# A change to a kernel

A Trainium2 kernel in Tile for eight cores. Each change is traced through the code before it is run; then its result is given, and at the end why.

## The inputs

From the reference program:

~~~python
D_MODEL = 1024
BATCH = 1
SEQ = 1024
DEPTH = 1
DEC_BATCH = 1
DEC_SEQ = 256
PAST_LEN = 128
GRID_W = 64
D_MIX = D_MODEL
NA_HEADS = 8
NA_HEAD_DIM = D_MIX // 2 // NA_HEADS
NA_KH = 8
NA_KW = 16
DIFF_HEADS = 4
DIFF_HALF_DIM = D_MIX // 2 // DIFF_HEADS // 2
DIFF_V_DIM = 2 * DIFF_HALF_DIM
W_NA = NA_HEADS * NA_HEAD_DIM
W_DIFF = DIFF_HEADS * DIFF_V_DIM
D_IN = 3 * W_NA + 3 * W_DIFF
Q_BLOCK = 128
T5_BUCKETS = 32
T5_MAX_DIST = 128
N_EXPERTS = 16
CAPACITY_FACTOR = 2
D_EXPERT = 2816
EPS = 1e-6
kernel_name = 'hymba_na_diff_ec_encoder'
_drawn_inputs = setup_float32
def setup_float32(seed: int = 0) -> dict:
    key = jax.random.key(0)
    ks = jax.random.split(key, 20)
    f32 = jnp.float32
    nrm = lambda k, shape, s: (jax.random.normal(k, shape, f32) * s)
    return {
        'x_prompt': nrm(ks[0], (BATCH, SEQ, D_MODEL), 1.0),
        'x_sample': nrm(ks[1], (DEC_BATCH, DEC_SEQ, D_MODEL), 1.0),
        'mix_norm_w': 1.0 + nrm(ks[2], (DEPTH, D_MODEL), 0.02),
        'w_in': nrm(ks[3], (DEPTH, D_MODEL, D_IN), D_MODEL ** -0.5),
        'na_rpb': nrm(ks[4], (DEPTH, NA_HEADS, 2 * NA_KH - 1, 2 * NA_KW - 1), 0.2),
        'na_norm_w': 1.0 + nrm(ks[5], (DEPTH, NA_HEAD_DIM), 0.02),
        't5_table': nrm(ks[6], (T5_BUCKETS, DIFF_HEADS), 0.2),
        'lambda_q1': nrm(ks[7], (DEPTH, DIFF_HALF_DIM), 0.1),
        'lambda_k1': nrm(ks[8], (DEPTH, DIFF_HALF_DIM), 0.1),
        'lambda_q2': nrm(ks[9], (DEPTH, DIFF_HALF_DIM), 0.1),
        'lambda_k2': nrm(ks[10], (DEPTH, DIFF_HALF_DIM), 0.1),
        'subln_w': 1.0 + nrm(ks[11], (DEPTH, DIFF_V_DIM), 0.02),
        'w_out': nrm(ks[12], (DEPTH, D_MIX, D_MODEL), D_MIX ** -0.5),
        'ffn_norm_w': 1.0 + nrm(ks[13], (DEPTH, D_MODEL), 0.02),
        'w_router': nrm(ks[14], (DEPTH, D_MODEL, N_EXPERTS), D_MODEL ** -0.5),
        'w_gate': nrm(ks[15], (DEPTH, N_EXPERTS, D_MODEL, D_EXPERT), D_MODEL ** -0.5),
        'w_up': nrm(ks[16], (DEPTH, N_EXPERTS, D_MODEL, D_EXPERT), D_MODEL ** -0.5),
        'w_down': nrm(ks[17], (DEPTH, N_EXPERTS, D_EXPERT, D_MODEL), D_EXPERT ** -0.5),
        'final_norm_w': 1.0 + nrm(ks[18], (D_MODEL,), 0.02),
    }
def setup_float32(seed=0):
    import zlib
    import numpy as np
    out = dict(_drawn_inputs(seed))
    spreads = {}
    factors = {'na_norm_w': 3.61,
     'lambda_k1': 189.248,
     'lambda_q2': 6.619,
     'lambda_k2': 8.0,
     'subln_w': 5.106,
     'ffn_norm_w': 4.322,
     'final_norm_w': 24.401,
     'lambda_q1': 64.0}
    for name, (base, spread) in spreads.items():
        noise = np.random.default_rng([zlib.crc32(name.encode()), seed]).standard_normal(out[name].shape)
        drawn = base * np.exp(spread * noise) if base else spread * noise
        out[name] = __import__('jax').numpy.asarray(drawn.astype(out[name].dtype))
    for name, factor in factors.items():
        out[name] = (out[name] * factor).astype(out[name].dtype)
    return out
def setup_inputs():
    return {k: jnp.asarray(v).astype(jnp.bfloat16) for k, v in setup_float32(0).items()}
~~~

## The kernel

This version passes the check below. Parts that the changes do not touch are left out, as marked.

~~~python
import math
from contextlib import ExitStack
import ml_dtypes
import numpy as np
import concourse.bass as bass
from concourse import masks, mybir
from concourse.libnrt import PhysicalAddress
from concourse.replica_groups import get_dma_mask_from_physical, logical_to_physical_core_id
DT = mybir.dt
F32, BF16 = DT.float32, DT.bfloat16
ENG = mybir.EngineType
ACTF = mybir.ActivationFunctionType
ALU = mybir.AluOpType
AX = mybir.AxisListType
PSUM = bass.MemoryType.PSUM
DRAM = bass.MemoryType.DRAM
D = 1024
NT = 10
KC = 8
EPS = 1e-6
FF = 2816
NF = FF // 128
LAM_INIT = 0.8 - 0.6 * math.exp(-0.3 * 0)
NEG = -1e30
TW = 2048
N1, N2, N3 = 13, 9, 2
NA = (N1 + N2) // 2
GROUPS = [list(range(8))]
def input_shard_spec():
    eight = ("core_a", "core_b", "hbm")
    return {
        "na_rpb": (None, eight, None, None),
        "t5_table": (None, ("core_a", "core_b")),
        "w_gate": (None, eight, None, None),
        "w_up": (None, eight, None, None),
        "w_down": (None, eight, None, None),
    }
def _t5_onehot():
    rel = np.arange(-TW // 2 - 128, TW // 2)
    n = np.abs(rel)
    max_exact = 8
    with np.errstate(divide="ignore"):
        large = max_exact + (
            np.log(np.maximum(n, 1).astype(np.float32) / np.float32(max_exact)).astype(np.float32)
            / np.float32(math.log(128 / max_exact)) * np.float32(8)
        ).astype(np.int32)
    large = np.minimum(large, 15)
    bucket = np.where(rel > 0, 16, 0) + np.where(n < max_exact, n, large)
    return (np.arange(32)[:, None] == bucket[None, :]).astype(ml_dtypes.bfloat16)
def _na_colmask():
    c = np.arange(64)
    cs = np.clip(c - 8, 0, 48)
    ok = (c[None, :] >= cs[:, None]) & (c[None, :] < cs[:, None] + 16)
    m = np.where(ok, 0.0, NEG).astype(ml_dtypes.bfloat16)
    return np.ascontiguousarray(np.concatenate([m, m], 0)[::-1])
DBG = None
def kernel(tc, ins, outs):
    nc = tc.nc
    def dbg(name, ap):
        if DBG is not None and name in DBG:
            nc.sync.dma_start(out=DBG[name], in_=ap)
    V, S, G, PE = nc.vector, nc.scalar, nc.gpsimd, nc.tensor
    pid = nc.sync.partition_id()
    es = ExitStack()
    with es:
        enter = es.enter_context
        cst = enter(tc.tile_pool(name="cst", bufs=1))
        ps = enter(tc.tile_pool(name="ps", bufs=2, space=PSUM))
        dram = enter(tc.tile_pool(name="dram", bufs=1, space=DRAM))
        def psA(shape=(128, 1024), dt=F32):
            return ps.tile(list(shape), dt, name="pA", tag="A")
        def psB(shape=(128, 512), dt=F32):
            return ps.tile(list(shape), dt, name="pB", tag="B")
        def psC(shape=(128, 512), dt=F32):
            return ps.tile(list(shape), dt, name="pC", tag="C")
        rot = [0]
        def copy_any(out, in_):
            rot[0] += 1
            if rot[0] % 2:
                V.tensor_copy(out, in_)
            else:
                S.copy(out, in_)
        s_ms = ExitStack()
        s_ms.enter_context(tc.manual_schedule(engines={ENG.PE, ENG.Activation, ENG.DVE, ENG.Pool}))
        idf = cst.tile([128, 128], F32, name="idf")
        masks.make_identity(nc, idf[:])
        idb = cst.tile([128, 128], BF16, name="idb")
        V.tensor_copy(idb[:], idf[:])
        ones = cst.tile([128, 128], F32, name="ones")
        V.memset(ones[:], 1.0)
        onesb = cst.tile([128, 1], BF16, name="onesb")
        V.memset(onesb[:], 1.0)
        zerob = cst.tile([128, 16], BF16, name="zerob")
        V.memset(zerob[:], 0.0)
        mhalf = cst.tile([128, 16], F32, name="mhalf")
        V.memset(mhalf[:], -0.5)
        def rsqrt_mean(out, ss, n):
            G.tensor_scalar(out, ss, 1.0 / n, EPS, op0=ALU.mult, op1=ALU.add)
            p, f = out.shape[0], out.shape[1]
            G.tensor_tensor(out, out, mhalf[:p, :f], op=ALU.pow)
        def exchange(pairs, **pattern):
            with tc.collective(replica_groups=GROUPS, shared_outs=[o[:] for o, _ in pairs], sems=1) as cc:
                (recv,) = cc.sems
                inc = 0
                for o, i in pairs:
                    inc += cc.remote_dma_broadcast_einops(o[:], i if isinstance(i, bass.AP) else i[:], remote_sem=recv, **pattern)
                cc.wait_inc(recv, inc, acquire=[o[:] for o, _ in pairs])
        def a2a(*pairs):
            exchange(pairs, rearrange="R p S f -> S p R f")
        def gather(*pairs):
            exchange(pairs, repeat="R p f -> S p R f")
        def to_first(cc, recv, dst, src):
            for arm in tc.SwitchCoreId([ENG.Pool]):
                rank = arm.logical % 8
                phys = [logical_to_physical_core_id(arm.logical - rank + r, arm.pa.node_id) for r in range(8)]
                routes = [get_dma_mask_from_physical(p, phys[0]) for p in phys]
                to = PhysicalAddress.from_phys(phys[0], node_id=arm.pa.node_id)
                cc.remote_dma(dst[:, rank, :], src, remote_sem=recv, pid=to.pnc, routing_id=to.rid, dma_engine_mask=routes[rank])
                if rank == 0:
                    cc.wait_inc(recv, sum(m.bit_count() for m in routes), acquire=[dst[:]])
        fwb = cst.tile([128, D], BF16, name="fwb")
        iota = cst.tile([128, 128], BF16, name="iota")
        x2n = cst.tile([128, D], F32, name="x2n")
        x2s = cst.tile([32, D], F32, name="x2s")
        xe = [cst.tile([128, KC, 160], BF16, name=f"xe{e}") for e in range(2)]
        gix = cst.tile([128, 4], F32, name="gix")
        gsl = gix[:, 0::2]
        where = cst.tile([128, 8, 2], BF16, name="where")
        gss = cst.tile([32, 2], F32, name="gss")
        selT = cst.tile([128, 16, 128], BF16, name="selT")
        rowns = cst.tile([32, 8, 2], F32, name="rowns")
        selTs = cst.tile([128, 2, 2, 32], BF16, name="selTs")
        s_early = ExitStack()
        early = s_early.enter_context(tc.tile_pool(name="early", bufs=1))
        wo = early.tile([128, KC, D], BF16, name="wo")
        ffb = early.tile([128, D], BF16, name="ffb")
        wr = early.tile([128, KC, 16], F32, name="wr")
        sub8 = early.tile([128, 128], F32, name="sub8")
        nlam = early.tile([128, 1], F32, name="nlam")
        nw = early.tile([128, 64], BF16, name="nw")
        xo = early.tile([128, D], BF16, name="xo")
        xos = early.tile([32, D], BF16, name="xos")
        low = cst.tile([128, 128], BF16, name="low")
        sel6 = cst.tile([6, 2, 128], BF16, name="sel6")
# ... lines 145 to 147 left out
        rcvn = early.tile([128, 8, 64], F32, name="rcvn")
        rcvd = early.tile([128, 8, 128], F32, name="rcvd")
        s_att = ExitStack()
        s_p1 = ExitStack()
        att = s_att.enter_context(tc.tile_pool(name="att", bufs=1))
        sndn = att.tile([128, 8, 64], F32, name="sndn")
        sndd = att.tile([128, 8, 128], F32, name="sndd")
        QA = att.tile([128, 1280], BF16, name="QA")
        QD = att.tile([128, 1280], BF16, name="QD")
        KA = att.tile([128, 1280], BF16, name="KA")
        KD = att.tile([128, 1280], BF16, name="KD")
        KL = att.tile([128, 1280], BF16, name="KL")
        QZ = att.tile([128, 1280], BF16, name="QZ")
        G.memset(QZ[0:64, :], 0.0)
        VH = att.tile([128, NT, 192], BF16, name="VH")
        VL = att.tile([128, NT, 192], BF16, name="VL")
        td = att.tile([128, TW], BF16, name="td")
        tbe = att.tile([128, 15, 64], BF16, name="tbe")
        tbi = att.tile([128, 15, 64], BF16, name="tbi")
        onat = att.tile([128, NT, 64], F32, name="onat")
        sq = att.tile([128, NT, 64], F32, name="sq")
        snds = att.tile([128, 2, 192], F32, name="snds")
        p1 = s_p1.enter_context(tc.tile_pool(name="p1", bufs=1, side="right"))
        s_x, s_tb, s_t1 = ExitStack(), ExitStack(), ExitStack()
        xxp = s_x.enter_context(tc.tile_pool(name="xxp", bufs=1, side="right"))
        tb = s_tb.enter_context(tc.tile_pool(name="tb", bufs=1, side="right"))
        t1 = s_t1.enter_context(tc.tile_pool(name="t1", bufs=1, side="right"))
        xp = ins["x_prompt"][0].rearrange("(t p) d -> p t d", p=128)
        xs = ins["x_sample"][0].rearrange("(t p) d -> p t d", p=128)
        xx = {}
        def load_x(t2):
            xx[t2] = xxp.tile([128, 2, D], BF16, name="xx", tag="xx", bufs=5)
            nc.sync.dma_start(out=xx[t2][:], in_=xp[:, t2:t2 + 2, :] if t2 < 8 else xs)
        w = t1.tile([128, KC, 7, 64], BF16, name="w")
        mixw = p1.tile([128, KC], F32, name="mixw")
        mixb = p1.tile([128, KC], BF16, name="mixb")
        nc.sync.dma_start(out=mixb[:], in_=ins["mix_norm_w"][0].rearrange("(k p) -> p k", p=128), allow_slow_non_contiguous=True)
        load_x(8)
        win = ins["w_in"][0].rearrange("(k p) e -> p k e", p=128)
        def load_w(k0):
            for j in range(5):
                base = (0, 1536, 512, 2048, 1024)[j]
                nc.sync.dma_start(out=w[:, k0:k0 + 4, j, :], in_=win[:, k0:k0 + 4, bass.ds(pid * 64 + base, 64)])
            nc.sync.dma_start(out=w[:, k0:k0 + 4, 5:7, :].rearrange("p k b c -> p k (b c)"), in_=win[:, k0:k0 + 4, bass.ds((pid // 2) * 128 + 2560, 128)])
        load_w(0)
        t5c = t1.tile([32, 1], BF16, name="t5c")
        nc.sync.dma_start(out=t5c[:], in_=ins["t5_table"][:, :], allow_slow_non_contiguous=True)
        oh = t1.tile([32, TW + 128], BF16, name="oh")
        nc.sync.dma_start(out=oh[:], in_=nc.inline_tensor(_t5_onehot(), name="t5oh")[:, :])
        load_w(4)
        pad = t1.tile([17, 128], BF16, name="pad")
# ... lines 199 to 201 left out
        padd = dram.tile([17, 128], BF16, name="padd")
# ... lines 203 to 205 left out
        tbr = tb.tile([128, 15, 64], BF16, name="tbr")
        for h in range(2):
            nc.sync.dma_start(out=tbr[h * 64:(h + 1) * 64], in_=bass.AP(pb.tensor, pb.offset + h * 128, [[1, 64], [128, 15], [1, 64]]))
        cm = tb.tile([128, 64], BF16, name="cm")
        nc.sync.dma_start(out=cm[:], in_=nc.inline_tensor(_na_colmask(), name="nacm")[:, :])
        trow = t1.tile([1, TW + 128], BF16, name="trow")
        trd = dram.tile([1, TW + 128], BF16, name="trd")
        tdr = tb.tile([128, TW], BF16, name="tdr")
        wh = p1.tile([128, KC, 448], BF16, name="wh")
        wl = p1.tile([128, KC, 448], BF16, name="wl")
        def scale_w(k0):
            for k in range(k0, k0 + 4):
                wk = w[:, k].rearrange("p b c -> p (b c)")
                S.activation(wh[:, k, :], wk, ACTF.Copy, scale=mixw[:, k:k + 1])
                V.scalar_tensor_tensor(wl[:, k, :], wk, mixw[:, k:k + 1], wh[:, k, :], op0=ALU.mult, op1=ALU.subtract)
        ss = p1.tile([128, 10], F32, name="ss")
        rstd = p1.tile([128, 10], F32, name="rstd")
        xT = p1.tile([128, KC, 1280], BF16, name="xT")
        def stats(t2):
            for t in (t2, t2 + 1):
                xt = xx[t2][:, t - t2, :]
                j = xxp.tile([128, D], BF16, name="junka")
                pt = psA([128, 1024], BF16)
                for k in range(KC):
                    PE.transpose(pt[:, k * 128:(k + 1) * 128], xt[:, k * 128:(k + 1) * 128], idb[:])
                S.activation(j[:], xt, ACTF.Square, accum_out=ss[:, t:t + 1])
                V.tensor_copy(xT[:, :, t * 128:(t + 1) * 128], pt[:].rearrange("p (k f) -> p k f", k=KC))
                yield
        V.tensor_copy(mixw[:], mixb[:])
        for _ in stats(8):
            pass
        rsqrt_mean(rstd[:, 8:10], ss[:, 8:10], D)
        def spread_rstd(t0, t1_):
            n = (t1_ - t0) * 128
            dg = p1.tile([128, 4, 128], F32, name="dg", tag="dg", bufs=1)
            rb = p1.tile([128, 512], F32, name="rb", tag="rb", bufs=2)
            for t in range(t0, t1_):
                V.tensor_scalar(dg[:, t - t0, :], idf[:], rstd[:, t:t + 1], None, op0=ALU.mult)
            yield
            pr = psA()
            PE.matmul(pr[:, :n], ones[:], dg[:].rearrange("p t f -> p (t f)")[:, :n], start=True, stop=True)
            S.copy(rb[:, :n], pr[:, :n])
            rbs.append(rb)
            yield
        rbs = []
        pts = []
        for i in range(0, TW + 128, 512):
            n = min(512, TW + 128 - i)
            pt = (psB, psC, psB, psC, psA)[i // 512]()
            PE.matmul(pt[:1, :n], t5c[:], oh[:, i:i + n], start=True, stop=True)
            pts.append((i, n, pt))
        for _ in spread_rstd(8, 10):
            pass
        scale_w(0)
        scale_w(4)
        load_x(4)
        load_x(6)
        for i, n, pt in pts:
            (S.copy if n > 128 else V.tensor_copy)(trow[:, i:i + n], pt[:1, :n])
        nc.sync.dma_start(out=trd[:], in_=trow[:])
        base = trd[:, :]
        nc.sync.dma_start(out=tdr[:], in_=bass.AP(base.tensor, base.offset + 1, [[1, 128], [1, TW]]))
        lam = early.tile([1, 4, 64], BF16, name="lam")
# ... lines 269 to 271 left out
        subw = early.tile([128, 128], BF16, name="subw")
        nc.sync.dma_start(out=subw[:], in_=ins["subln_w"][:, :].to_broadcast([128, 128]))
        ffc = early.tile([128, KC], BF16, name="ffc")
        nc.sync.dma_start(out=ffc[:], in_=ins["ffn_norm_w"][0].rearrange("(k p) -> p k", p=128), allow_slow_non_contiguous=True)
        wrb = early.tile([128, KC, 16], BF16, name="wrb")
        nc.sync.dma_start(out=wrb[:], in_=ins["w_router"][0].rearrange("(k p) e -> p k e", p=128))
# ... lines 278 to 282 left out
        jb = tb.tile([128, 128], BF16, name="jb")
        G.memset(jb[:], 0.0)
        G.affine_select(out=jb[:], in_=jb[:], compare_op=ALU.not_equal, fill=1.0, base=-127, pattern=[[1, 128]], channel_multiplier=1)
        def project(i, n, mids, fills):
            t0, t1_ = i // 128, (i + n) // 128
            sl = slice(i, i + n)
            def fill():
                for g in fills.pop(0) if fills else ():
                    next(g)
            pp2 = psA()
            pqk = [pp2[:, 0:512], pp2[:, 512:1024]]
            for k in range(KC):
                for si, src in enumerate((wh, wl)):
                    for c in (0, 1):
                        PE.matmul(pqk[c][:, :n], src[:, k, c * 128:(c + 1) * 128], xT[:, k, sl], start=k + si == 0, stop=k == KC - 1 and si == 1)
                for g in mids.get(k, ()):
                    next(g)
            rb = rbs.pop(0)
            lo, hi = slice(0, 64), slice(64, 128)
            fs = []
            for c in (0, 1):
                f = p1.tile([128, 512], F32, name="qkf", tag="qkf", bufs=2)
                V.scalar_tensor_tensor(f[:, :n], pqk[c][:, :n], 0.125 if c == 0 else 1.0, rb[:, :n], op0=ALU.mult, op1=ALU.mult)
                fs.append(f[:, :n])
            for (A, X), f in zip(((QA, QD), (KA, KD)), fs):
                S.copy(A[lo, sl], f[lo])
                S.copy(X[hi, sl], f[hi])
                if A is QA:
                    V.tensor_tensor(A[hi, sl], f[lo], A[lo, sl], op=ALU.subtract)
                    V.tensor_tensor(X[lo, sl], f[hi], X[hi, sl], op=ALU.subtract)
                    G.tensor_copy(QZ[hi, sl], X[hi, sl])
                else:
                    V.tensor_tensor(KL[lo, sl], f[lo], A[lo, sl], op=ALU.subtract)
                    V.tensor_tensor(KL[hi, sl], f[hi], X[hi, sl], op=ALU.subtract)
                    G.tensor_copy(A[hi, sl], A[lo, sl])
                    G.tensor_copy(X[lo, sl], X[hi, sl])
            fill()
            for t in range(t0, t1_):
                pt = psB()
                m = 0
                for k in range(KC):
                    for src in (wh, wl):
                        PE.matmul(pt[:, :192], xT[:, k, t * 128:(t + 1) * 128], src[:, k, 256:448], start=m == 0, stop=m == 15)
                        m += 1
                S.activation(VH[:, t, :], pt[:, :192], ACTF.Copy, scale=rstd[:, t:t + 1])
                V.scalar_tensor_tensor(VL[:, t, :], pt[:, :192], rstd[:, t:t + 1], VH[:, t, :], op0=ALU.mult, op1=ALU.subtract)
                fill()
        def tables():
            for i in range(0, TW, 512):
                pt = (psB, psC)[i // 512 % 2]()
                PE.matmul(pt[:, :512], jb[:], tdr[:, i:i + 512], start=True, stop=True)
                copy_any(td[:, i:i + 512], pt[:, :512])
            yield
            for i, n, ps_ in ((0, 512, psB), (512, 448, psC)):
                pt = ps_()
                PE.matmul(pt[:, :n], jb[:], tbr[:].rearrange("p a b -> p (a b)")[:, i:i + n], start=True, stop=True)
                copy_any(tbe[:].rearrange("p a b -> p (a b)")[:, i:i + n], pt[:, :n])
            G.tensor_copy(tbi[:], tbe[:])
            G.memset(tbi[64:128, 3, :], NEG)
            G.memset(tbi[0:64, 11, :], NEG)
            yield
        def lam_steps():
            V.tensor_scalar(sub8[:], subw[:], 1.0 - LAM_INIT, None, op0=ALU.mult)
            lp = early.tile([1, 2, 64], F32, name="lp")
            V.tensor_tensor(lp[:], lam[:, 0::2, :], lam[:, 1::2, :], op=ALU.mult)
            le = early.tile([1, 2], F32, name="le")
            V.tensor_reduce(le[:], lp[:], axis=AX.X, op=ALU.add)
            S.activation(le[:], le[:], ACTF.Exp)
            V.tensor_tensor(wr[:], wrb[:], ffc[:].unsqueeze(2).to_broadcast([128, KC, 16]), op=ALU.mult)
            yield
            nl = early.tile([1, 1], F32, name="nl")
            V.tensor_tensor(nl[:], le[:, 1:2], le[:, 0:1], op=ALU.subtract)
            V.tensor_scalar(nl[:], nl[:], -LAM_INIT, None, op0=ALU.add)
            yield
            lps = psA()
            PE.matmul(lps[:, :1], ones[0:1, :], nl[:], start=True, stop=True)
            yield
            V.tensor_copy(nlam[:], lps[:, :1])
            yield
        def chained(*gens):
            for g in gens:
                yield from g
        def softmax_rows(pool, np_, lg, s_, af, tagp):
            sc = pool.tile([np_, 16], F32, name=f"sc{tagp}")
            V.tensor_scalar(sc[:], lg, s_, None, op0=ALU.mult)
            m1 = pool.tile([np_, 2], F32, name=f"m1{tagp}")
            V.tensor_reduce(m1[:, 0:1], sc[:], axis=AX.X, op=ALU.max, negate=True)
            yield
            S.activation(sc[:], sc[:], ACTF.Exp, bias=m1[:, 0:1], accum_out=m1[:, 1:2])
            yield
            V.reciprocal(m1[:, 1:2], m1[:, 1:2])
            V.tensor_scalar(af, sc[:], m1[:, 1:2], None, op0=ALU.mult)
        def rank_rows(pool, a, e, nb, tagp, src=None, psum=None, **kw):
            row = pool.tile([128, nb * 128], F32, name=f"row{tagp}{e}", **kw)
            for i in range(0, nb, 4):
                g = min(4, nb - i)
                pt = (psum or psB)()
                if src is None:
                    dgr = pool.tile([128, 4, 128], F32, name=f"dgr{tagp}", bufs=2)
# ... lines 382 to 388 left out
        def rank_count(pool, a, row, e, rank, nb, tagp, by_sign, gbufs=2, by_pool=()):
            n = nb * 128
            signs = {}
            if by_sign:
                neg = pool.tile([128, nb], F32, name=f"neg{tagp}{e}")
                V.tensor_scalar(neg[:], a[:, :, e], -1.0, None, op0=ALU.mult)
            for r in by_sign:
                signs[r] = pool.tile([128, n], BF16, name=f"sg{tagp}", tag=f"sg{tagp}", bufs=len(by_sign))
# ... lines 397 to 399 left out
            for r in by_pool:
                gm = pooled[r] = pool.tile([128, n], BF16, name=f"gmp{tagp}", bufs=len(by_pool))
# ... lines 402 to 407 left out
            for r in order:
                gm = pooled.get(r) or signs.get(r) or pool.tile([128, n], BF16, name=f"gm{tagp}", bufs=gbufs)
# ... lines 410 to 412 left out
                eq = pool.tile([128, 128], BF16, name=f"eq{tagp}", bufs=4)
# ... lines 414 to 424 left out
        def slot_gates(pool, sel_of, a, nb, ns, out, tagp, more=None):
            w = 4 if more else 2
            ah = pool.tile([128, 2, nb, w], BF16, name=f"ah{tagp}")
            for e in range(2):
                V.tensor_copy(ah[:, e, :, 0], a[:, :, e])
                V.tensor_tensor(ah[:, e, :, 1], a[:, :, e], ah[:, e, :, 0], op=ALU.subtract)
                if more:
                    V.tensor_copy(ah[:, e, :, 2:4], more[:])
            yield
            pt = psA()
            for e in range(2):
                for r in range(nb):
                    PE.matmul(pt[:ns, w * e:w * e + w], sel_of(r, e), ah[:, e, r], start=r == 0, stop=r == nb - 1)
            V.tensor_reduce(out[:], pt[:ns, :2 * w].rearrange("p (q i) -> p q i", i=2), axis=AX.X, op=ALU.add)
            yield
        def sample_chain():
            ys = smp.tile([32, D], F32, name="ys")
            ods = smp.tile([32, 4, 128], F32, name="ods")
            odw = smp.tile([32, 4, 128], F32, name="odw")
            n4 = smp.tile([32, 4], F32, name="n4s")
            jk = smp.tile([32, 128], F32, name="jks")
# ... lines 446 to 458 left out
            yh = smp.tile([32, D], BF16, name="yhs")
            yl = smp.tile([32, D], BF16, name="yls")
# ... lines 461 to 464 left out
            ysT = smp.tile([128, 2, KC, 32], BF16, name="ysT")
# ... lines 466 to 472 left out
            x2aT = smp.tile([128, KC, 32], F32, name="x2aT")
# ... lines 474 to 484 left out
            h2s = smp.tile([32, D], BF16, name="h2s")
            s2s = smp.tile([32, 2], F32, name="s2s")
# ... lines 487 to 497 left out
            x2Ts = smp.tile([128, KC, 32], F32, name="x2Ts")
            pt = psA()
            for dc in range(KC):
                PE.transpose(pt[:, dc * 32:(dc + 1) * 32], x2s[:, dc * 128:(dc + 1) * 128], idf[:32, :32])
            yield
            V.tensor_copy(x2Ts[:].rearrange("p k f -> p (k f)"), pt[:, :256])
            yield
            lg = psA()
            for dc in range(KC):
                PE.matmul(lg[:32, :16], x2Ts[:, dc, :], wr[:, dc, :], start=dc == 0, stop=dc == KC - 1)
            yield
            affs = smp.tile([32, 16], F32, name="affs")
            parts = softmax_rows(smp, 32, lg[:32, :16], s2s[:, 0:1], affs[:], "s")
            next(parts)
            V.scalar_tensor_tensor(h2s[:], x2s[:], s2s[:, 0:1], ffb[:32], op0=ALU.mult, op1=ALU.mult)
            dhs = dram.tile([8, 32, D], BF16, name="dhs")
            exchange([(dhs, h2s)], repeat="R p f -> S R p f")
            yield
            next(parts)
            yield
            for _ in parts:
                pass
            dbg("x2s", x2s[:])
            dbg("affs", affs[:])
            das = dram.tile([32, 8, 2], F32, name="das")
            exchange([(das, affs[:].rearrange("p (s e) -> p s e", e=2))], rearrange="R p S f -> S p R f")
            ams = cst.tile([128, 2, 2], F32, name="ams")
            for j in range(4):
                nc.sync.dma_start(out=ams[j * 32:(j + 1) * 32], in_=das[:, j::4, :])
            hs = smp.tile([128, 2, D], BF16, name="hs")
# ... lines 528 to 530 left out
            ranks = early.tile([128, 2, 2], F32, name="ranks")
            rws = [rank_rows(early, ams, e, 2, "s", psum=psA) for e in range(2)]
            yield
            for e in range(2):
                for _ in rank_count(early, ams, rws[e], e, ranks, 2, "s", ()):
                    pass
                if e == 0:
                    yield
            drs = dram.tile([256, 2], F32, name="drs")
            nc.sync.dma_start(out=drs[:].rearrange("(b p) e -> p b e", p=128), in_=ranks[:])
            sels = cst.tile([128, 2, 2, 32], BF16, name="sels")
# ... lines 542 to 545 left out
            pu = psA()
            for dc in range(KC):
                for r in range(2):
                    PE.matmul(pu[:, dc * 64:(dc + 1) * 64], hs[:, r, dc * 128:(dc + 1) * 128], sels[:, r].rearrange("p e s -> p (e s)"), start=r == 0, stop=r == 1)
            for e in range(2):
                copy_any(xe[e][:, :, 128:160], pu[:, :512].rearrange("p (k e s) -> p k e s", k=KC, e=2)[:, :, e, :])
            yield
            exchange([(rowns, drs)], rearrange="R (S p) e -> S p R e")
            yield from slot_gates(ff, lambda r, e: sels[:, r, e, :], ams, 2, 32, gss, "s")
        chain = sample_chain()
        G.tensor_tensor(tbr[:], tbr[:], cm[:].unsqueeze(1).to_broadcast([128, 15, 64]), op=ALU.add)
        s0, s2, s4, s6 = (stats(t) for t in (0, 2, 4, 6))
        tabs, lams = tables(), lam_steps()
        project(1024, 256, {}, [[s0], [s0, s2], [s2]])
        rsqrt_mean(rstd[:, 0:4], ss[:, 0:4], D)
        s_t1.close()
        pp = s_att.enter_context(tc.tile_pool(name="pp", bufs=2, reuse_waits="tile"))
        def attend(X, KX, hp, qt, tok0, nkeys, bias, vcol, vn, emit, kick):
            qs = slice(qt * 128, (qt + 1) * 128)
            nk = (nkeys + 127) // 128
            vs = slice(vcol, vcol + vn)
            st = psA()
            for _ in range(kick):
                PE.matmul(st[:, :512], idb[:], wo[:, 0, 0:512], start=True, stop=True)
            for a in range(0, nkeys, 512):
                n = min(512, nkeys - a)
                ks = slice(tok0 + a, tok0 + a + n)
                PE.matmul(st[:, a:a + n], X[:, qs], KX[:, ks], start=True, stop=False)
                if hp:
                    PE.matmul(st[:, a:a + n], QZ[:, qs], KL[:, ks], start=False, stop=True)
                else:
                    PE.matmul(st[:, a:a + n], X[0:64, qs], KL[0:64, ks], start=False, stop=True)
            mn = pp.tile([128, 1], F32, name="mn", bufs=4)
            p = pp.tile([128, 1024], F32, name="p", bufs=3)
            V.tensor_tensor_reduce(p[:, :nkeys], st[:, :nkeys], bias, -1.0, 3.0e38, op0=ALU.add, op1=ALU.min, accum_out=mn[:])
            den = pp.tile([128, 1], F32, name="den", bufs=5)
            yield
            S.activation(p[:, :nkeys], p[:, :nkeys], ACTF.Exp, bias=mn[:], scale=-1.0, accum_out=den[:])
            yield
            rd = pp.tile([128, 1], F32, name="rd", bufs=5)
            V.reciprocal(rd[:], den[:])
            th = pp.tile([128, 8, 128], BF16, name="th")
            tl = pp.tile([128, 8, 128], BF16, name="tl")
            for b in range(0, nk, 4):
                pt = psB()
                g = min(4, nk - b)
                for j in range(g):
# ... lines 593 to 596 left out
                src = pt[:cn, :g * 128].rearrange("p (j f) -> p j f", f=128)
                S.copy(th[:cn, b:b + g, :], src)
                V.tensor_tensor(tl[:cn, b:b + g, :], src, th[:cn, b:b + g, :], op=ALU.subtract)
            yield
# ... lines 601 to 610 left out
        def diff(qt):
            prompt = qt < 8
            tok0 = 0 if prompt else 1024
            q0 = qt * 128 - tok0
            n = 1024 if prompt else 256
            dst = sndd[:, qt, :] if prompt else snds[:, qt - 8, 64:192]
            return attend(QD, KD, 64, qt, tok0, n, td[:, 1024 - q0:1024 - q0 + n], 64, 128, dst, 0)
# ... lines 618 to 632 left out
        def na_norm(t0, t1, dst):
            n = t1 - t0
            G.tensor_tensor(sq[:, t0:t1, :], onat[:, t0:t1, :], onat[:, t0:t1, :], op=ALU.mult)
            n1 = att.tile([128, n], F32, name=f"n1_{t0}")
            yield
            V.tensor_reduce(n1[:], sq[:, t0:t1, :], axis=AX.X, op=ALU.add)
            rsqrt_mean(n1[:], n1[:], 64)
            G.tensor_tensor(sq[:, t0:t1, :], onat[:, t0:t1, :], n1[:].unsqueeze(2).to_broadcast([128, n, 64]), op=ALU.mult)
            G.tensor_tensor(dst, sq[:, t0:t1, :], nw[:].unsqueeze(1).to_broadcast([128, n, 64]), op=ALU.mult)
            yield
        asides = []
        def pipeline(units, hooks):
            n = len(units)
            live = []
            for i in range(n + 4):
                if i < n:
                    live.append(units[i]())
                for d in (0, 1, 2, 4, 3):
                    if 0 <= i - d < n:
                        next(live[i - d])
                    if d == 0:
                        for g in asides:
                            next(g)
                for g in asides:
                    next(g)
                for h in hooks.get(i - 4, ()):
                    h()
                yield
        def unit(kind, qt):
            return lambda: {"d": diff, "n": na, None: lambda _: iter(range(5))}[kind](qt)
        rs = att.tile([32, 8, 192], F32, name="rs")
# ... lines 664 to 669 left out
        n1s = att.tile([128, 2], F32, name="n1s")
        def sample_norm():
            V.tensor_tensor(sq[:, 8:10, :], onat[:, 8:10, :], onat[:, 8:10, :], op=ALU.mult)
            V.tensor_reduce(n1s[:], sq[:, 8:10, :], axis=AX.X, op=ALU.add)
            rsqrt_mean(n1s[:], n1s[:], 64)
            G.tensor_tensor(sq[:, 8:10, :], onat[:, 8:10, :], n1s[:].unsqueeze(2).to_broadcast([128, 2, 64]), op=ALU.mult)
            G.tensor_tensor(snds[:, :, 0:64], sq[:, 8:10, :], nw[:].unsqueeze(1).to_broadcast([128, 2, 64]), op=ALU.mult)
            ds_snd = dram.tile([256, 192], F32, name="ds_snd")
            nc.sync.dma_start(out=ds_snd[:].rearrange("(t p) f -> p t f", p=128), in_=snds[:])
            exchange([(rs, ds_snd)], rearrange="R (S p) f -> S p R f")
        hooks[3] = [sample_norm]
        attention = pipeline([unit(k, qt) for k, qt in order], hooks)
        A = attention
        def rest_rstd():
            rsqrt_mean(rstd[:, 4:8], ss[:, 4:8], D)
            yield
        r0, r4 = spread_rstd(0, 4), spread_rstd(4, 8)
        next(r0)
        project(0, 512, {0: [tabs], 1: [s4], 2: [s4], 3: [tabs], 4: [r0], 5: [s6], 6: [s6]}, [[A, rest_rstd()], [A], [A], [r4, A, A], [A]])
        s_tb.close()
        s_x.close()
        smp = s_att.enter_context(tc.tile_pool(name="smp", bufs=1, reuse_waits="tile"))
        def run(i):
            asides[:] = [chain] if 14 <= i < 26 else []
            if i >= total - 2:
                asides.append(extra)
            next(attention)
            if 29 <= i < 32:
                next(chain, None)
        def more():
            for i in (14, 15, 16):
                run(i)
                yield
        total = len(order) + 4
        M = more()
        project(512, 512, {0: [A], 1: [A], 2: [r4, A], 3: [A, lams], 4: [A, lams], 5: [A, lams], 6: [A, lams], 7: [A]}, [[], [], [M], [M], [M]])
        G.iota(iota[:], pattern=[[1, 128]], base=0, channel_multiplier=0, allow_small_or_imprecise_dtypes=True)
        G.iota(where[:, :, 0], pattern=[[0, 8]], base=0, channel_multiplier=1, allow_small_or_imprecise_dtypes=True)
        G.iota(where[:, :, 1], pattern=[[128, 8]], base=0, channel_multiplier=0, allow_small_or_imprecise_dtypes=True)
        G.memset(low[:], -1.0)
        G.affine_select(out=low[:], in_=low[:], compare_op=ALU.is_ge, fill=0.0, base=0, pattern=[[-1, 128]], channel_multiplier=1)
        s_p1.close()
        s_w = ExitStack()
        wpools = [s_w.enter_context(tc.tile_pool(name="wts1", bufs=N1, side="right", reuse_waits="tile"))]
# ... lines 714 to 722 left out
        def load_next(n=1):
            for _ in range(n):
# ... lines 725 to 728 left out
                t = wpools[i].tile([128, KC, 256], BF16, name=f"w{i}", tag="w")
# ... lines 730 to 739 left out
        def used(keys):
            for key in keys:
                free.append(slot[key])
            load_next(len(keys))
        def more_slots(stack, name, n, **kw):
            wpools.append(stack.enter_context(tc.tile_pool(name=name, bufs=n, reuse_waits="tile", **kw)))
            free[:0] = [len(wpools) - 1] * n
            load_next(n)
        slot = {}
        load_next(4)
        def step():
            next(chain, None)
        na_steps = chained(na_norm(0, 4, sndn[:, 0:4, :]), na_norm(4, 8, sndn[:, 4:8, :]))
        def na_next():
            next(na_steps)
        def na_send():
            next(na_steps)
            a2a((rcvn, sndn))
        accs = []
        def out_proj(yT, e0, first):
            for h in range(2):
                if first:
                    accs.append(psA())
                m = 0
                for k in range(4):
                    for i in range(2):
                        PE.matmul(accs[h][:, :512], yT[:, k, i, :], wo[:, e0 + k, h * 512:(h + 1) * 512], start=first and m == 0, stop=not first and m == 7)
                        m += 1
        def na_chain():
            yield
            y = rcvn[:].rearrange("p r f -> p (r f)")
            yh = att.tile([128, 512], BF16, name="yhn")
            yl = att.tile([128, 512], BF16, name="yln")
            S.copy(yh[:], y)
            yield
            V.tensor_tensor(yl[:], y, yh[:], op=ALU.subtract)
            yield
            yT = att.tile([128, 4, 2, 128], BF16, name="yTn")
            pt = psA([128, 4, 2, 128], BF16)
            for i, src in enumerate((yh, yl)):
                for k in range(4):
                    PE.transpose(pt[:, k, i, :], src[:, k * 128:(k + 1) * 128], idb[:])
            yield
            V.tensor_copy(yT[:], pt[:])
            yield
            out_proj(yT, 0, True)
            yield
        for i, f in ((3, na_next), (4, na_next), (7, na_next)):
# ... lines 788 to 797 left out
        next(chain)
        next(extra)
        next(extra)
        s_att.close()
        if DBG is not None and DBG.get("stop") == 2:
            s_ms.close()
            s_w.close()
# ... lines 805 to 808 left out
        hhp = s_hh.enter_context(tc.tile_pool(name="hhp", bufs=1, side="right", reuse_waits="tile"))
        hh = hhp.tile([128, 8, D], BF16, name="hh")
        sel = hhp.tile([128, 8, 2, 128], BF16, name="sel")
        am = hhp.tile([128, 8, 2], F32, name="am")
        rank = hhp.tile([128, 8, 2], F32, name="rank")
        gus = hhp.tile([128, NA, 4, 32], F32, name="gus")
        group = []
        def ahead(b):
            if b in (0, 3, 7):
                group[:] = [(psB if b == 7 else psC)([128, 4, 4, 32]), b]
            pt, b0 = group
            for i, nm in enumerate(("g", "u")):
                for j in range(2):
                    for k in range(KC):
                        PE.matmul(pt[:, b - b0, 2 * i + j, :], wt[nm, 0, b][:, k, j * 128:(j + 1) * 128], xe[0][:, k, 128:160],
                                  start=k == 0, stop=k == KC - 1)
        def ahead_out(b, copy):
            pt, b0 = group
            copy(gus[:, b0:b + 1], pt[:, :b + 1 - b0])
        rown = hhp.tile([128, 8, 2], F32, name="rown")
        s_mid = ExitStack()
        mid = s_mid.enter_context(tc.tile_pool(name="mid", bufs=1, reuse_waits="tile"))
        od = mid.tile([128, 4, 128], F32, name="od", tag="sgp", bufs=5)
        neg1 = mid.tile([128, 1], F32, name="neg1")
        yd = mid.tile([128, 4, 128], F32, name="yd", tag="sgp", bufs=5)
        n4 = mid.tile([128, 4], F32, name="n4")
        jk = mid.tile([128, 128], F32, name="jkp")
        jk2 = mid.tile([128, 128], F32, name="jkq")
        r4 = rcvd[:].rearrange("p (h i) f -> p h i f", i=2)
        for g in range(2):
            hs_ = slice(2 * g, 2 * g + 2)
            V.scalar_tensor_tensor(od[:, hs_, :], r4[:, hs_, 1, :], nlam[:], r4[:, hs_, 0, :], op0=ALU.mult, op1=ALU.add)
        for h in (0, 1):
            S.activation(jk[:], od[:, h, :], ACTF.Square, accum_out=n4[:, h:h + 1])
        for h in (2, 3):
            V.scalar_tensor_tensor(jk2[:], od[:, h, :], 1.0, od[:, h, :], op0=ALU.mult, op1=ALU.mult, accum_out=n4[:, h:h + 1])
        V.tensor_tensor(yd[:], od[:], sub8[:].unsqueeze(1).to_broadcast([128, 4, 128]), op=ALU.mult)
        rsqrt_mean(n4[:], n4[:], 128)
        yh = mid.tile([128, 4, 128], BF16, name="yhd")
        yl = mid.tile([128, 4, 128], BF16, name="yld")
        ydT = mid.tile([128, 4, 2, 128], BF16, name="ydT")
# ... lines 850 to 862 left out
        x2T = mid.tile([128, KC, 128], F32, name="x2T", tag="x2T")
        h2 = mid.tile([128, D], BF16, name="h2")
        s2 = mid.tile([128, 2], F32, name="s2")
# ... lines 866 to 881 left out
        aff = mid.tile([128, 16], F32, name="aff")
        for i, _ in enumerate(softmax_rows(mid, 128, lg[:, :16], s2[:, 0:1], aff[:], "p")):
            if i == 1:
                ahead_out(2, S.copy)
        aff3 = mid.tile([128, 16, 3], BF16, name="aff3")
        rest = mid.tile([128, 16], F32, name="rest")
# ... lines 888 to 891 left out
        pt = psC([128, 128], BF16)
        PE.transpose(pt[:48, :], aff3[:].rearrange("p e i -> p (e i)"), idb[:])
        ahead(3)
        affT = mid.tile([48, 128], BF16, name="affT")
# ... lines 896 to 899 left out
        rowsrc = hhp.tile([6, 8, 128], BF16, name="rowsrc")
# ... lines 901 to 906 left out
        hd = dram.tile([8, 128, D], BF16, name="hd")
        nc.sync.dma_start(out=hd[:].rearrange("r p d -> p r d"), in_=hh[:])
        def one_hot(e):
            for r in range(8):
                (G if e == 0 and r > 6 else V).tensor_scalar(sel[:, r, e, :], iota[:], rank[:, r, e:e + 1], None, op0=ALU.is_equal)
        def pick():
            for dc in range(KC):
                if dc % 2 == 0:
                    pt = psC()
                for r in range(8):
                    PE.matmul(pt[:, dc % 2 * 128:dc % 2 * 128 + 128], hh[:, r, dc * 128:(dc + 1) * 128], sel[:, r, 0, :], start=r == 0, stop=r == 7)
                if dc % 2:
                    (S.copy if dc % 4 == 1 else V.tensor_copy)(xe[0][:, dc - 1:dc + 1, 0:128], pt[:, :256].rearrange("p (k f) -> p k f", f=128))
        rowp = rank_rows(mid, am, 0, 8, "p", rowsrc, tag="x2T")
        for i, _ in enumerate(rank_count(mid, am, rowp, 0, rank, 8, "p", (2, 3, 4, 5, 6), gbufs=2, by_pool=(7,))):
# ... lines 922 to 934 left out
        ff = enter(tc.tile_pool(name="ff", bufs=1, reuse_waits="tile"))
        yall = [hh]
        ddy = dram.tile([8, 32, D], BF16, name="ddy")
        ysall0 = ff.tile([128, 2, D], BF16, name="ysall0")
# ... lines 939 to 941 left out
        def second_rank():
            row = rank_rows(ff, am, 1, 8, "p", rowsrc, psum=psA)
            yield
            yield from rank_count(ff, am, row, 1, rank, 8, "q", ())
        later = second_rank()
        tok = ff.tile([128, 1], DT.uint32, name="tok")
        xg = ff.tile([128, D], BF16, name="xg")
        so = ff.tile([128, 16, 128], BF16, name="so")
        def second_rows():
            pt = psB([128, KC, 128], BF16)
            for k in range(KC):
                PE.transpose(pt[:, k, :], xg[:, k * 128:(k + 1) * 128], idb[:])
            V.tensor_copy(xe[1][:, 0:4, 0:128], pt[:, 0:4])
            S.copy(xe[1][:, 4:8, 0:128], pt[:, 4:8])
# ... lines 956 to 970 left out
        def own_choice():
            sos = ff.tile([32, 2, 8, 32], BF16, name="sos")
# ... lines 973 to 993 left out
        def gate_up(e):
            hT = ff.tile([128, NF, 160], BF16, name="hT", tag="hT")
            for b in range(11):
# ... lines 997 to 1005 left out
                sg = ff.tile([128, 320], F32, name="sg", tag="sg", bufs=2)
# ... lines 1007 to 1018 left out
        def down(e, hT, b, yT_, after=None):
            for j in range(2):
                pt = psC()
                for f in range(NF):
                    PE.matmul(pt[:, :160], wt["d", e, b, f // 8][:, f % 8, j * 128:(j + 1) * 128], hT[:, f, :], start=f == 0, stop=f == NF - 1)
                copy_any(yT_[:, 2 * b + j, :], pt[:, :160])
                if j == 0 and after:
                    after()
            used([("d", e, b, f) for f in range(3)])
        def natural(e, yT_, b0, b1, np_=128):
            n = (b1 - b0) * 256
            ye = ff.tile([np_, D], BF16, name=f"ye{np_}", tag=f"ye{np_}", bufs=2)
            pt = psB([np_, D], BF16)
            sl = slice(0, 128) if np_ == 128 else slice(128, 160)
            for i, k in enumerate(range(2 * b0, 2 * b1)):
                PE.transpose(pt[:, i * 128:(i + 1) * 128], yT_[:, k, sl], idb[:])
            V.tensor_scalar(ye[:, :n], pt[:, :n], gsl[:, e:e + 1] if np_ == 128 else gss[:, e:e + 1], None, op0=ALU.mult)
            return ye
        def combine(acc, np_, l, r, c0, first, last):
            n = r[0].shape[-1]
            for i in range(len(l)):
                PE.matmul(acc[:np_, c0:c0 + n], l[i], r[i], start=first and i == 0, stop=last and i == len(l) - 1)
        def yT_tile():
            return ff.tile([128, KC, 160], BF16, name="yeT", tag="yeT", bufs=2)
        ysall1 = ff.tile([128, 2, D], BF16, name="ysall1")
# ... lines 1044 to 1056 left out
        fs = ff.tile([128, 5], F32, name="fs")
        jk = ff.tile([128, D], BF16, name="fjk")
# ... lines 1059 to 1061 left out
        def send(b0, b1):
            ye = natural(1, yT1, b0, b1)
            pieces = []
            for b in range(b1 - b0):
                dst = wpools[free.pop(0)].tile([128, KC, 256], BF16, name="yq", tag="w")
                gather((dst, ye[:, b * 256:(b + 1) * 256]))
                pieces.append([dst[:, r, :] for r in range(8)])
            return pieces
        def send_s(b0, b1):
            yes = natural(1, yT1, b0, b1, 32)
            n = (b1 - b0) * 256
            dq = dram.tile([8, 32, n], BF16, name=f"dq{b0}")
            exchange([(dq, yes[:, :n])], repeat="R p f -> S R p f")
            nc.sync.dma_start(out=ysall1[:, :, b0 * 256:b1 * 256], in_=dq[:].rearrange("(b r) p d -> (r p) b d", b=2))
        qs = []
        def middle():
            qs.append(send(2, 3))
# ... lines 1079 to 1093 left out
        yw = ff.tile([128, D], F32, name="yw")
# ... lines 1095 to 1108 left out
        fin = s_fin.enter_context(tc.tile_pool(name="fin", bufs=1, side="right", reuse_waits="tile"))
        oqs = [fin.tile([128, 8, 512], BF16, name=f"oq{q}") for q in range(2)] + [fin.tile([32, 8, D], BF16, name="oqs")]
        def emit(i, np_, c, make):
            ob = ff.tile([np_, c.stop - c.start], BF16, name=f"ob{i}")
            make(ob[:])
            to_first(cc, cc.sems[i], oqs[i], ob[:])
            with tc.If(pid == 0):
                nc.sync.dma_start(out=outs[0 if np_ == 128 else 1][0].rearrange("(r p) d -> p r d", p=np_)[:, :, c], in_=oqs[i][:])
        def inv_norm(np_, a, b):
            fr = ff.tile([np_, 1], F32, name=f"fr{np_}")
            V.tensor_scalar(fr[:], fs[:np_, a:a + 1], fs[:np_, b:b + 1], EPS, op0=ALU.add, op1=ALU.add)
            G.tensor_tensor(fr[:], fr[:], mhalf[:np_, 0:1], op=ALU.pow)
            return fr
# ... lines 1122 to 1138 left out
~~~

## The check

Each version is built for the chip and then run in the instruction-level simulator with its race detector on. The run must end, and the outputs must be finite and agree with the reference within bounds. A version can fail by a data race, a semaphore race, a deadlock, NaN or inf, wrong values, a read of memory that it has not written, or a refusal by the build. The simulator fills memory that was never written with NaN and refuses most reads of bytes that still belong to an earlier tile. Tile gives a tile its slot at its first write; tiles of one tag take their slots in the order in which the code first writes them, while other ready work may be reordered; a deadlock over slots is found when the kernel is built.

## Change 1, to the kernel above

~~~diff
--- before.py
+++ after.py
@@ -223,17 +223,22 @@
         xT = p1.tile([128, KC, 1280], BF16, name="xT")
         def stats(t2):
             for t in (t2, t2 + 1):
-                xt = xx[t2][:, t - t2, :]
-                j = xxp.tile([128, D], BF16, name="junka")
                 pt = psA([128, 1024], BF16)
                 for k in range(KC):
-                    PE.transpose(pt[:, k * 128:(k + 1) * 128], xt[:, k * 128:(k + 1) * 128], idb[:])
-                S.activation(j[:], xt, ACTF.Square, accum_out=ss[:, t:t + 1])
-                V.tensor_copy(xT[:, :, t * 128:(t + 1) * 128], pt[:].rearrange("p (k f) -> p k f", k=KC))
+                    PE.transpose(pt[:, k * 128:(k + 1) * 128], xx[t2][:, t - t2, k * 128:(k + 1) * 128], idb[:])
+                (S.copy if t % 2 and t2 < 8 else V.tensor_copy)(xT[:, :, t * 128:(t + 1) * 128], pt[:].rearrange("p (k f) -> p k f", k=KC))
                 yield
+        def squares(t2):
+            for t in (t2, t2 + 1):
+                j = xxp.tile([128, D], BF16, name="junka")
+                S.activation(j[:], xx[t2][:, t - t2, :], ACTF.Square, accum_out=ss[:, t:t + 1])
+            yield
         V.tensor_copy(mixw[:], mixb[:])
-        for _ in stats(8):
+        for _ in (*stats(8), *squares(8)):
             pass
+        pt = psB()
+        for _ in range(14):
+            PE.matmul(pt[:, :128], idb[:], idb[:], start=True, stop=True)
         rsqrt_mean(rstd[:, 8:10], ss[:, 8:10], D)
         def spread_rstd(t0, t1_):
             n = (t1_ - t0) * 128
@@ -254,9 +259,10 @@
             pt = (psB, psC, psB, psC, psA)[i // 512]()
             PE.matmul(pt[:1, :n], t5c[:], oh[:, i:i + n], start=True, stop=True)
             pts.append((i, n, pt))
-        for _ in spread_rstd(8, 10):
-            pass
+        r8 = spread_rstd(8, 10)
+        next(r8)
         scale_w(0)
+        next(r8)
         scale_w(4)
         load_x(4)
         load_x(6)
@@ -543,12 +549,12 @@
                 for e in range(2):
                     V.tensor_scalar(sels[:, r, e, :], iota[:, :32], ranks[:, r, e:e + 1], None, op0=ALU.is_equal)
             yield
-            pu = psA()
+            pu = psB()
             for dc in range(KC):
                 for r in range(2):
                     PE.matmul(pu[:, dc * 64:(dc + 1) * 64], hs[:, r, dc * 128:(dc + 1) * 128], sels[:, r].rearrange("p e s -> p (e s)"), start=r == 0, stop=r == 1)
             for e in range(2):
-                copy_any(xe[e][:, :, 128:160], pu[:, :512].rearrange("p (k e s) -> p k e s", k=KC, e=2)[:, :, e, :])
+                S.copy(xe[e][:, :, 128:160], pu[:, :512].rearrange("p (k e s) -> p k e s", k=KC, e=2)[:, :, e, :])
             yield
             exchange([(rowns, drs)], rearrange="R (S p) e -> S p R e")
             yield from slot_gates(ff, lambda r, e: sels[:, r, e, :], ams, 2, 32, gss, "s")
@@ -556,7 +562,7 @@
         G.tensor_tensor(tbr[:], tbr[:], cm[:].unsqueeze(1).to_broadcast([128, 15, 64]), op=ALU.add)
         s0, s2, s4, s6 = (stats(t) for t in (0, 2, 4, 6))
         tabs, lams = tables(), lam_steps()
-        project(1024, 256, {}, [[s0], [s0, s2], [s2]])
+        project(1024, 256, {}, [[], [s0, s0], [s2, s2, squares(0), squares(2)]])
         rsqrt_mean(rstd[:, 0:4], ss[:, 0:4], D)
         s_t1.close()
         pp = s_att.enter_context(tc.tile_pool(name="pp", bufs=2, reuse_waits="tile"))
@@ -684,8 +690,7 @@
             rsqrt_mean(rstd[:, 4:8], ss[:, 4:8], D)
             yield
         r0, r4 = spread_rstd(0, 4), spread_rstd(4, 8)
-        next(r0)
-        project(0, 512, {0: [tabs], 1: [s4], 2: [s4], 3: [tabs], 4: [r0], 5: [s6], 6: [s6]}, [[A, rest_rstd()], [A], [A], [r4, A, A], [A]])
+        project(0, 512, {0: [tabs], 1: [s4], 2: [s4], 3: [tabs, r0], 5: [s6], 6: [s6, r0], 7: [squares(4), squares(6)]}, [[A, rest_rstd()], [A], [A], [r4, A, A], [A]])
         s_tb.close()
         s_x.close()
         smp = s_att.enter_context(tc.tile_pool(name="smp", bufs=1, reuse_waits="tile"))
@@ -780,7 +785,8 @@
                 for k in range(4):
                     PE.transpose(pt[:, k, i, :], src[:, k * 128:(k + 1) * 128], idb[:])
             yield
-            V.tensor_copy(yT[:], pt[:])
+            for k in (0, 2):
+                S.copy(yT[:, k:k + 2], pt[:, k:k + 2])
             yield
             out_proj(yT, 0, True)
             yield
@@ -795,9 +801,9 @@
         dbg("sndd", sndd[:])
         dbg("snds", snds[:])
         a2a((rcvd, sndd))
-        next(chain)
         next(extra)
         next(extra)
+        next(chain)
         s_att.close()
         if DBG is not None and DBG.get("stop") == 2:
             s_ms.close()
~~~

### Trace

1. Hunks in order.
 - (a) `stats` keeps the transposes and the copy into `xT`. Odd prompt tiles copy on ScalarE. It touches tag A.
 - (b) New `squares(t2)` does two `Square` activations into `junka` and `ss`.
 - (c) Fourteen matmuls go into a fresh `psB()` tile.
 - (d) `r8` is stepped by hand around `scale_w(0)`. It touches `dg`, `rb`, tag A, `rbs`.
 - (e) `pu` moves from tag A to tag B, and its two copies go to ScalarE.
 - (f) The fills of `project(1024, ...)` change.
 - (g) The mids of `project(0, ...)` change: `r0` sits at 3 and 6, `squares(4)` and `squares(6)` at 7.
 - (h) The `yT` copy becomes two ScalarE copies.
 - (i) `next(chain)` moves behind both `next(extra)`.

2. Does every column of `ss` get written before `rsqrt_mean` reads it? `squares` has its `yield` after the loop, so one `next` runs both tiles. Columns 8 and 9: `(*stats(8), *squares(8))` exhausts both generators before `ss[:, 8:10]` is read. Columns 0 to 3: `project(1024, 256, ...)` calls `fill()` once after the Q/K part and once for each of t = 8 and 9. That is three calls for three lists, and the last holds `squares(0), squares(2)`. `rsqrt_mean(rstd[:, 0:4], ...)` follows. Columns 4 to 7: mid 7 runs `squares(4)` and `squares(6)`, and the first `fill()` after the k loop runs `rest_rstd()`. All ten columns precede their readers, and Tile orders ACT to Pool by the tile's accesses.

3. Is `xT` complete for each projection? `s0` and `s2` each get two nexts, giving t = 0, 1, 2, 3 before `project(0, 512)`. `s4` gets mids 1 and 2, and `s6` gets mids 5 and 6, giving t = 4 to 7 before `project(512, 512)`. For t2 = 8 the copies stay on VectorE. For t = 1 the source view is [128, 8, 128] bf16 in PSUM and the output has the same shape in SBUF. The Trainium skill's PSUM page lets ScalarE read any dtype at a multiple of its element size, so the new operand is legal.

4. Are the `xx` tiles still alive for the later squares? Five loads (8, 4, 6 printed; those of 0 and 2 not printed) use `bufs=5`. The last reads are in mid 7 of `project(0, ...)`, and `s_x.close()` comes after that call. `junka` is rewritten only by ScalarE and read by nobody. This closes.

5. Can the warm-up tile block tag B? It takes one of two slots, and its only accessors are 14 PE matmuls with `start=True, stop=True`, each 128 columns in one bank. `idb` was written by `V.tensor_copy(idb[:], idf[:])`. Next come `pts`: i = 0 takes B, 512 C, 1024 B, 1536 C, 2048 A. The second B of `pts` needs the warm-up slot, whose release depends on PE work already issued ahead. No later instruction is needed, so there is no cycle. The outer name `pt` is reassigned by the `pts` loop, and the functions assign their own.

6. `r8`: the first `next` writes `dg` columns t = 8, 9. The second issues the matmul into `pr`, the copy to `rb`, and `rbs.append(rb)`. `pts[4]` holds one A slot until the `trow` copies, and `pr` takes the other, which the `stats(8)` copies free. `project(1024, ...)` then pops that `rb`. `scale_w` touches none of these buffers.

7. `r0` is started in mid 3 instead of before the call. At k = 3 VectorE writes `dg`; at k = 6, after `s6`, PE reads it, ScalarE copies to `rb` and appends. `rbs.pop(0)` comes after the k loop, so the list is not empty. Tag A: `pp2` holds one slot throughout; the other serves t = 4, 5, 6, 7 and then `pr`. Each tenant is freed by a copy that needs nothing later on PE: t = 4 by VectorE, 5 by ScalarE, 6 by VectorE, 7 by ScalarE, then `pr` by `S.copy`. Five tenants pass through, all after `pp2`, taken from free slots. `dg` has one buffer; `r4` writes it only in a later fill, after `r0`'s matmul was issued. No cycle.

8. Which chain step is the moved `next(chain)`, and does it need tag A? `accs` takes two A slots in `out_proj(yT, 0, True)`, and these stay open (`stop=not first and m == 7`). `na_chain` takes six nexts; the asides at `i >= total - 2` give four, if `extra` is that generator, which is in lines left out. The two explicit nexts would then be the `yT` copy and `out_proj`. A tag A request after that would wait for a result made later on PE, a deadlock.
 The step can be narrowed down by names. `pu` reads `hs`, from `smp`, closed by `s_att.close()`. The step after it calls `slot_gates(ff, ...)`, and `ff` is bound only later. So the last `next(chain)` before the close cannot be past the `pu` step, and is likely that step. That step now says `pu = psB()` and asks for no A slot.

9. Can tag B be stuck there? `attend` takes B for transposes, copied out by `S.copy` and the VectorE subtract, all issued earlier. `ahead` takes B only at b = 7, and reads `xe[0][:, :, 128:160]`, which this step writes, so it comes after. `pu` covers 8 × 64 = 512 fp32 columns, exactly one bank. Each `dc` finishes r = 0, 1 before the next `start=True`, so cleared bits harm no open sum. Both copies read [128, 8, 32] views. Dropping two `copy_any` calls leaves the parity of `rot` unchanged.

10. Does `out_proj` ahead of `pu` create a ring? It needs `rcvn` through `yh`, `yl`, `yT` and a slot freed by the two `yT` copies. None needs `pu`. The moved step holds no exchange, so the collective order is unchanged.

11. The two `yT` copies: k = 0 covers 0 and 1, k = 2 covers 2 and 3, each [128, 2, 2, 128] from a 2 KiB bf16 tile. All of `yT` is written before `out_proj` reads it.

12. The riskiest new access is the chain step issued while both A slots are held by `accs`; `pu = psB()` closes it. Statistics columns, `rbs` and tag order also close. Remaining doubt lies in the left-out steps around `extra`. The forecast is a pass.

Verdict before the run: it passes the check (chance of passing: 85 in 100).

### Result

The version passed the check.

## Why change 1 passed

A near version deadlocked:

~~~text
concourse.bass_interp.DeadlockException: Deadlock detected!
Tile w0_2866 (needed by I-2867, InstDMACopy from kernel.py::739) is waiting for a slot of tag 'w' of pool 'wts1' (bufs=13); all of that tag's slots are held by w0_1089, w0_1091, w0_1093, w0_1095, w0_1097, w0_1159, w0_1272, w0_1387, w0_1453, w0_1507, w0_1571, w0_1625, w0_1686.
Tile pA_2073 (needed by I-2074, InstMatmult from kernel.py::554) is waiting for a slot of tag 'A' of pool 'ps' (bufs=2); all of that tag's slots are held by pA_2055, pA_2064.
If the tiles on a line above must be live at the same time, raise bufs= for their tag or give some of them another tag.
[cut]
~~~

From that version to this one:

~~~diff
--- before.py
+++ after.py
@@ -260,7 +260,8 @@
             PE.matmul(pt[:1, :n], t5c[:], oh[:, i:i + n], start=True, stop=True)
             pts.append((i, n, pt))
-        for _ in spread_rstd(8, 10):
-            pass
+        r8 = spread_rstd(8, 10)
+        next(r8)
         scale_w(0)
+        next(r8)
         scale_w(4)
         load_x(4)
@@ -549,5 +550,5 @@
                     V.tensor_scalar(sels[:, r, e, :], iota[:, :32], ranks[:, r, e:e + 1], None, op0=ALU.is_equal)
             yield
-            pu = psA()
+            pu = psB()
             for dc in range(KC):
                 for r in range(2):
~~~

The likeliest break is the moved `next(chain)`, now behind both `next(extra)`. The sixth step of `na_chain` runs `out_proj(yT, 0, True)`, which appends two `psA()` tiles to `accs`. With `start=first and m == 0, stop=not first and m == 7` those sums stay open for a later `out_proj` call. Tag A has `bufs=2`, so neither slot is free when the chain step runs. The line that keeps it right is `pu = psB()`.

In the near version that line is `pu = psA()`. The message names pA_2073, needed by I-2074, an InstMatmult, with tag A held by pA_2055 and pA_2064. Each `out_proj` half issues 4 × 2 = 8 matmuls, which fits 2055 to 2064 to 2073 exactly, so the holders are the two `accs` tiles. The waiter is `pu`: the diff's second hunk starts at line 549 of the near version, which puts `pu = psA()` at 551 and its matmul at 554, the line in the message. The `r8` lines also differ between the two versions, but they only place `scale_w(0)` between the two steps of `spread_rstd(8, 10)`. Both versions ask there for one tag A tile, `pr`, which `S.copy` frees long before this point. The 13 held `w` slots of `wts1` are likely a consequence: weight loads wait for work behind the stuck matmul.

In the kernel before the change `pu` also used tag A, but `next(chain)` stood before both `next(extra)`, so it took its slot before `accs`. The deciding rule, that a tile waits until one of its tag's `bufs` slots is released, comes from the code and the message.

The trace in hindsight. The forecast was right. Steps 8 and 9 decided it: both A slots held by `accs`, `pu` on tag B. Recounted: six nexts of `na_chain`, two asides per tick over two ticks, leaving two explicit nexts; 8 × 64 = 512 columns for `pu`. Step 8 identified `extra` with `na_chain` although its binding is left out. The near message supports that, since the spacing of the ids matches two halves of eight matmuls before `pu`. The pass settles the doubt about `extra` in step 12 for this build; nothing here was run on a chip.

To carry over. When a generator step is moved past code that opens PSUM accumulators kept for later, count the slots of each tag that step requests against those still held. A step that asks for the exhausted tag deadlocks if the held slots are released only by work that has to come after the step; give it another tag, raise `bufs`, or keep the step before the accumulators are opened.
